# A change to a kernel

A Trainium2 kernel in raw Bass. Each change is traced through the code before it is run; then its result is given, and at the end why.

## The inputs

From the reference program:

~~~python
D_MODEL = 1024
BATCH = 1
SEQ = 256
DEPTH = 1
MEM_LEN = 256
EPS = 1e-6
D_FF = 2816
FFN_RES_WEIGHT = 0.5
CONV_A_WIDTH = D_MODEL
CONV_A_K = 3
SSM_D_INNER = 2 * D_MODEL
SSM_HEAD_DIM = 64
SSM_HEADS = SSM_D_INNER // SSM_HEAD_DIM
SSM_GROUPS = 4
SSM_STATE = 128
SSM_CONV_K = 4
SSM_CHUNK = 128
SSM_CONV_CH = SSM_D_INNER + 2 * SSM_GROUPS * SSM_STATE
XATTN_HEADS = 4
XATTN_HEAD_DIM = D_MODEL // XATTN_HEADS
XATTN_SCALE = 1.0 / math.sqrt(XATTN_HEAD_DIM)
IN_SIZES = (CONV_A_WIDTH, CONV_A_WIDTH, CONV_A_WIDTH,
            SSM_D_INNER, SSM_CONV_CH, SSM_HEADS,
            D_MODEL, D_MODEL)
D_IN_PROJ = sum(IN_SIZES)
IN_SPLITS = tuple(int(v) for v in np.cumsum(IN_SIZES)[:-1])
DEPTH_2 = 2
N_A_LAYERS = DEPTH_2 // 2
N_B_LAYERS = DEPTH_2 - N_A_LAYERS
GDN_HEADS = 6
GDN_DK = 128
GDN_DV = 128
GDN_QK_W = GDN_HEADS * GDN_DK
GDN_V_W = GDN_HEADS * GDN_DV
CONV_K = 4
CHUNK = 64
SWA_HEADS = 12
SWA_KV_HEADS = 2
SWA_DH = 64
SWA_GROUP = SWA_HEADS // SWA_KV_HEADS
def setup_inputs(seed=0):
    out = dict(first_inputs(seed))
    for name, value in second_inputs(seed + 1).items():
        if name != "x":
            out[name + "_2"] = value
    return out
def setup_inputs(seed=0):
    import zlib
    import numpy as np
    out = dict(_drawn_inputs(seed))
    spreads = {}
    factors = {'ffn1_norm': 3.738,
     'ssm_conv_b': 3.065,
     'ssm_d': 6.445,
     'ssm_norm': 4.315,
     'xattn_norm': 8.0,
     'mem_norm': 8.0,
     'ffn2_norm': 6.115,
     'ln_mix_2': 3.074,
     'ln_ffn_2': 2.882,
     'ln_mem_2': 8.0,
     'gdn_norm_2': 5.333,
     'swa_sinks_2': 43.401,
     'ln_kv_2': 8.0}
    for name, (base, spread) in spreads.items():
        noise = np.random.default_rng([zlib.crc32(name.encode()), seed]).standard_normal(out[name].shape)
        drawn = base * np.exp(spread * noise) if base else spread * noise
        out[name] = jnp.asarray(drawn.astype(out[name].dtype))
    for name, factor in factors.items():
        out[name] = (out[name] * factor).astype(out[name].dtype)
    return out
~~~

## The kernel

This version passes the check below. Parts that the changes do not touch are left out, as marked.

~~~python
from contextlib import ExitStack
import numpy as np
import concourse.bass as bass
from concourse import mybir
F32 = mybir.dt.float32
F32R = mybir.dt.float32r
I32 = mybir.dt.int32
ALU = mybir.AluOpType
ACT = mybir.ActivationFunctionType
AX = mybir.AxisListType
P = 128
S = 256
# ... lines 13 to 62 left out
NHG = 8
# ... lines 64 to 79 left out
LEVELS = [1, 2, 4, 8, 16, 32, 64]
# ... lines 81 to 121 left out
def build(nc, x_in, mem_in, mem2_in, pos_in, w_in, par_in, ident_in, ones_in, tri_in, lvl_in, rope_in,
          band_in, out):
    ctx = ExitStack()
    with ctx:
        at = [(nc.sbuf_base + 31) // 32 * 32]
        names = [0]
        def place(name, shape, dt, kb):
            names[0] += 1
            return nc.alloc_sbuf_tensor_at(f"{name}_{names[0]}", shape, dt, offset=at[0] + int(kb * 1024))
# ... lines 131 to 136 left out
        HB = 88
        h_hi = place("h_hi", [P, FT, S], F32R, HB)
        h_lo = place("h_lo", [P, FT, S], F32R, HB + 22)
        WB = HB + 44
        CB = WB + 68
        ident = place("ident", [P, P], F32, CB)
# ... lines 143 to 147 left out
        cols = place("cols", [P, 4, 32], F32, CB + 6.5)
# ... lines 149 to 169 left out
        xbc = place("xbc", [P, 24, S], F32, WB)
        z = place("z", [P, 2, 2048], F32, WB + 24)
        sgb = place("sgb", [P, 2, D], F32, WB + 48)
        rows = [place("rows", [P, S], F32, WB + 48 + i) for i in range(8)]
        x_dt = place("x_dt", [P, 4, 2, 512], F32, HB)
# ... lines 175 to 181 stand in the diff
        v_n = place("v_n", [P, 2, D], F32, WB + 56)
        q_t = place("q_t", [P, KT, S], F32, WB)
        pr = [place("pr", [P, 2, S], F32, WB + 20 + 2 * i) for i in range(4)]
        pr_m = [place("pr_m", [P, 2, S], F32, WB + kb_) for kb_ in (20, 22, 64, 66)]
# ... lines 186 to 196 left out
        l2sq = [place("l2sq", [P, 2, S], F32, WB + 20 + 2 * i) for i in range(4)]
# ... lines 198 to 201 left out
        ones_at = place("ones_at", [P, 76], F32, CB + 7.3125)
# ... lines 203 to 234 left out
        bank = [ctx.enter_context(nc.psum_tensor(f"bank{i}", [P, 2, S], F32)) for i in range(8)]
        NB = 4
# ... lines 237 to 246 left out
        unit_done, unit_free = sem("unit_done"), sem("unit_free")
        s0_done, acc_part, x_up, x_turned, x_in_done = sem("s0_done"), sem("acc_part"), sem("x_up"), sem("x_turned"), sem("x_in_done")
        n_sq, n_sd, n_rs, n_xn, n_t, n_hi, n_lo = [sem(f"norm_{s}") for s in ("sq", "sd", "rs", "xn", "t", "hi", "lo")]
# ... lines 250 to 256 stand in the diff
                  "go_sum", "go_root", "go_rs", "go_hi", "rope_tab", "rope_sin", "rope_t", "gain_diag", "out_made", "out_rest",
                  "out_done"):
            sem(s)
        W = sems
        def bank_of(u):
            return bank[5 + u % 3]
# ... lines 263 to 285 left out
        def y_bank(g, c):
            return bank[4 + 2 * (g % 2) + c]
# ... lines 288 to 293 left out
        GDN_STEPS = ["zero", "bias"] + ROW_STEPS + ["bexp", "bone", "brec"]
# ... lines 295 to 297 left out
                eng.wait_ge(s, i)
            make().then_inc(s, 1)
        def unit_of(stage, what, i):
# ... lines 301 to 306 stand in the diff
            return unit_of(stage, "O", o)
        def run(steps):
            for _ in steps:
# ... lines 310 to 312 left out
        def stat(q, i):
            return small[:, 8 * q + 2 * (i % 4):8 * q + 2 * (i % 4) + 2]
        def flat(b):
            return b[:].rearrange("p a c -> p (a c)")
        def quads(b, n=4):
            return b[:].rearrange("p a (k c) -> p (a k) c", k=2)[:, 0:n, :]
# ... lines 319 to 322 left out
        def _(sp):
            for q, (c, h) in enumerate(PIECES):
# ... lines 325 to 327 left out
                if q == 4:
                    sp.dma_start(ident[:], ident_in).then_inc(W["loaded_const"], 16)
# ... lines 330 to 341 left out
        def _(pool):
            def lows(a, n):
                for q in range(a, n):
                    pool.wait_ge(hi_made, q + 1)
                    nc.gpsimd.tensor_tensor(w_lo[:, q % RAW, :], raw[:, q % RAW, :],
                                            w_hi[:, q % HI, :].bitcast(F32), ALU.subtract).then_inc(split_done, 1)
            def group_rstd(g):
                a = slice(2 * g, 2 * g + 2)
                pool.wait_ge(W["g_sq"], 2 * g + 2)
                nc.gpsimd.tensor_scalar(ostat[:, 1, a], ostat[:, 0, a], 1.0 / 512, EPS, ALU.mult, ALU.add).then_inc(W["g_ms"], 1)
                pool.wait_ge(W["g_ms"], g + 1)
                nc.gpsimd.tensor_tensor(ostat[:, 2, a], ostat[:, 1, a], minus_half[:], ALU.pow).then_inc(W["g_rs"], 1)
# ... lines 354 to 370 left out
            pool.wait_ge(W["half_set"], 1)
# ... lines 372 to 375 left out
            for n in range(3):
                pool.wait_ge(W["gexp"], n + 1)
                nc.gpsimd.tensor_tensor(gdec[:, 2 * n:2 * n + 2, :], gdec[:, 2 * n:2 * n + 2, :],
                                        tri[:].unsqueeze(1).to_broadcast([P, 2, 384]), ALU.mult).then_inc(W["gdecay"], 1)
# ... lines 380 to 382 left out
        def _(pe):
            mm = nc.tensor.matmul
            def row_stage(name, hi, lo, ready=None, tiles=2, sub=None, halves=(0, 1)):
                j0, n = sub or (0, NUM[name])
                for j in range(j0, j0 + n):
# ... lines 388 to 392 left out
                    for h in halves:
                        q = P0[name] + 2 * j + h
                        pe.wait_ge(split_done, q + 1)
                        for t in range(tiles):
                            for k in range(4):
# ... lines 398 to 401 left out
                                first, last = h == 0 and t == 0 and k == 0, h == 1 and t == tiles - 1 and k == 3
# ... lines 403 to 587 left out
            def attention(stage, q_of, k_of, v_of, probs, pt):
                heads, per, h0 = HEADS[stage], PER[stage], HEAD0[stage]
                def scores(i):
                    b = bank[i % 4]
                    if i >= 4:
                        pe.wait_ge(W["at_exp"], h0 + i - 3)
# ... lines 594 to 603 left out
                    m.then_inc(W["at_score"], 1)
# ... lines 605 to 673 left out
            pair_stage("short_out", h_hi, h_lo, lambda s, kt: pe.wait_ge(W["short_lo"], kt // 2 + 1))
# ... lines 675 to 682 left out
            for j in range(12):
                row_stage("xbc", u_hi, u_lo, sub=(j, 1))
                if j == 6:
                    b = start_unit(U0["cols"])
                    pe.wait_ge(W["row_step"], len(ROW_STEPS))
                    for c in range(2):
                        nc.tensor.transpose(b[:, 0, 32 * c:32 * c + 32], rows[6][0:32, c * P:c * P + P], ident[0:32, 0:32])
                        m = nc.tensor.transpose(b[:, 0, 64 + 32 * c:96 + 32 * c], rows[7][0:32, c * P:c * P + P], ident[0:32, 0:32])
# ... lines 691 to 695 left out
            def y_heads(hg):
                g = hg // 2
                if hg == 0:
# ... lines 699 to 724 stand in the diff
                    pe.wait_ge(W["g_n"], 2 * g + c + 1)
                    for t in range(4):
                        m = nc.tensor.transpose(quads(y_bank(g, c))[:, t, :], z[:, c, 512 * g + P * t:512 * g + P * t + P], ident[:])
                    m.then_inc(W["y_t"], 1)
            half("z", 0, 0)
            pe.wait_ge(W["conv_act"], 12)
            def scores(g):
                b = start_unit(U0["cb"] + g)
                mm(b[:, 0, :], xbc[:, 16 + g, 0:P], xbc[:, 20 + g, :], start=True, stop=True)
                mm(b[:, 1, 0:P], xbc[:, 16 + g, P:S], xbc[:, 20 + g, P:S], start=True, stop=True).then_inc(unit_done, 1)
# ... lines 735 to 760 left out
            def merged_turn(s):
                i = 2 * s
                pe.wait_ge(W["merged"], 2 * s + 2)
                for d in range(2):
# ... lines 765 to 767 left out
                    m.then_inc(W["mg_t"], 1)
            acc_stage("ssm_out", lambda q: pe.wait_ge(W["y_lo"], 8 if q >= 12 else 6), None, lambda: merged_turn(0),
# ... lines 770 to 775 left out
            proj_stage("mix", u_hi, u_lo, lambda s, kt: pe.wait_ge(W["m_lo"], 2 * s + kt // 4 + 1))
# ... lines 777 to 803 left out
            pair_stage("mem2v", um_hi, um_lo, sub=[(0, 1)])
            row_stage("ba", u_hi, u_lo, both_ready("mix_a"), tiles=1)
            for j in range(9):
# ... lines 807 to 818 stand in the diff
                for t in range(2):
                    m = mm(b[:, t, :], pick[:, (0 if stage == "gc" else 6) + 2 * n + t, :], rows_[:], start=True, stop=True)
                m.then_inc(unit_done, 1)
            b = start_unit(U0["bacols"])
            pe.wait_ge(W["g_step"], len(GDN_STEPS))
            for c in range(2):
                m = nc.tensor.transpose(b[:, 0, 64 * c:64 * c + 38], grow[6][0:38, c * P:c * P + P], ident[0:38, 0:38])
# ... lines 826 to 845 left out
            def extra(kind, n):
# ... lines 847 to 850 left out
                if kind == "vb":
# ... lines 852 to 854 left out
                    for h in range(3):
                        m = nc.tensor.transpose(quads(b)[:, h, :], qkv[:, 12 + h0 + h, c * P:c * P + P], ident[:])
                else:
                    mm(b[:, 0, :], qkv[:, 6 + n, 0:P], qkv[:, n, :], start=True, stop=True)
                    m = mm(b[:, 1, 0:P], qkv[:, 6 + n, P:S], qkv[:, n, P:S], start=True, stop=True)
# ... lines 860 to 868 stand in the diff
                    m = mm(b[:, c, :], mq[p0:p0 + 64, i // 2, c * P:c * P + P], mk[0][p0:p0 + 64, i // 2, :], start=True, stop=True)
                m.then_inc(W["at_score"], 1)
            def memory_turn(i):
                b = start_unit(tail_unit(f"T{i}"))
                pe.wait_ge(W["at_p"], m0 + i + 1)
                for c in range(2):
                    for mc in range(2):
                        m = nc.tensor.transpose(b[:, mc, c * P:c * P + P], pr_m[i][:, c, mc * P:mc * P + P], ident[:])
# ... lines 877 to 901 left out
            for li, lev in enumerate(LEVELS):
                last = li == len(LEVELS) - 1
# ... lines 904 to 941 left out
            def six(stage, ready, fn):
                for n in range(2):
# ... lines 944 to 946 left out
                    for h in range(3):
                        m = fn(bb[:, h, :], 3 * n + h)
# ... lines 949 to 955 stand in the diff
                    m = mm(quads(b)[:, t, :], a_t[:, h, c * P:c * P + P], vn[0][:, h, :], start=True, stop=c == 0)
                    if c:
                        m = mm(quads(b)[:, t, :], a_t[:, h, S:384], vn[1][:, h, :], start=False, stop=True)
                m.then_inc(W["o_made"], 1)
            def rule_turn(n):
                b = start_unit(tail_unit(f"N{n}"))
                pe.wait_ge(W["o_used"], n + 1)
                for t in range(3):
                    m = nc.tensor.transpose(quads(b)[:, t, :], og[:, n, t, :], ident[:])
                m.then_inc(unit_done, 1)
            def half_tiles(s, kts):
                for kt in kts:
# ... lines 968 to 972 left out
                    first, last = kt == 0, kt == (5 if s else 7)
                    mm(b, u_hi[:, kt, a], w_hi[:, q % HI:q % HI + 2, c], start=first, stop=False)
                    mm(b, u_hi[:, kt, a], w_lo[:, q % RAW:q % RAW + 2, c], start=False, stop=False)
                    m = mm(b, u_lo[:, kt, a], w_hi[:, q % HI:q % HI + 2, c], start=False, stop=last)
                    if last and s == 0:
                        m.then_inc(acc_part, 1)
                    if s and kt in (3, 5):
                        m.then_inc(piece_done, 2)
# ... lines 981 to 987 stand in the diff
            rule_out(1)
            six("v1", U0["lv"] + 1, lambda o, h: mm(o, fullY[:, 6 + h, :], r1[:, h, :], start=True, stop=True))
# ... lines 990 to 1032 left out
            def scores(i):
                b = score_banks[i % 3]
                if i >= 3:
                    pe.wait_ge(W["at_exp"], h2 + i - 2)
# ... lines 1037 to 1051 left out
                m.then_inc(W["at_score"], 1)
# ... lines 1053 to 1060 left out
            def heads_out(o):
                b = start_unit(att2_unit("O", o))
                pe.wait_ge(unit_free, att2_unit("T", 2 * o + 1) + 1)
                for t in range(2):
                    h = 2 * o + t
                    for mc in range(2):
                        p0 = P if h >= 4 and mc else 0
# ... lines 1068 to 1126 left out
        def _(act):
            fn = nc.scalar.activation
            def col(name, i=0, p0=0, p1=P):
                return par[p0:p1, PC[name] + i:PC[name] + i + 1]
# ... lines 1131 to 1183 left out
            def ffn(f, early, before_down=None, beside=None):
                name, norm = f"ffn{f}_up", f"ffn{f}"
                def gate(j, s):
# ... lines 1187 to 1193 left out
                    fn(act_g[j % 2][:, s, :], bank[FB[r % 3]][:, 0, :], ACT.Silu,
                       scale=stat_of(norm, "rstd")[:, s:s + 1]).then_inc(W["ffn_act"], 1)
# ... lines 1196 to 1251 left out
            for kt in range(KT):
                if kt % 4 == 0:
                    act.wait_ge(W[f"loaded_x{kt // 4}"], 16)
                fn(u_hi[:, kt, :], xf[:, kt, :], ACT.Identity, scale=col("ffn1_norm", kt)).then_inc(n_hi, 2)
# ... lines 1256 to 1278 left out
            for p in range(2):
                a = P0["gate_a"] + 4 * p
                after(a + 1)
                for s in range(2):
# ... lines 1283 to 1286 left out
                    fn(y_a[:, s, 512 * p:512 * p + 512], flat(bank[(G0["gate_a"] + 2 * p + s) % 4]), ACT.Sigmoid).then_inc(row_free, 1)
# ... lines 1288 to 1303 left out
            def conv(stage, wname, bname, dst, k, n, then=lambda j: None):
                def first(j):
# ... lines 1306 to 1324 left out
            def bc_load(hg):
                src = acs_dram[4 * hg:4 * hg + 4, :].rearrange("h s -> (h s)").rearrange("(o n) -> o n", o=1)
                act.dma_start(bc[hg % 2][:].rearrange("p h s -> p (h s)"), src.to_broadcast([P, 4 * S])).then_inc(W[f"bc_landed{hg % 2}"], 16)
            def beside(j):
# ... lines 1329 to 1333 left out
                if j == 7:
                    act.wait_ge(W["row_step"], len(ROW_STEPS))
                    act.dma_start(acs_dram, rows[7][0:32, :]).then_inc(W["scratch"], 16)
                if j == 9:
                    act.wait_ge(W["scratch"], 16)
# ... lines 1339 to 1344 left out
            def evict(name, p, dst):
                for s in range(2):
# ... lines 1347 to 1350 left out
                    i = fn(dst[:, s, 512 * p:512 * p + 512], flat(bank[(G0[name] + 2 * p + s) % 4]), ACT.Tanh, scale=0.5)
                    if name == "z":
                        i.then_inc(W["z_tanh"], 1)
                    else:
                        i.then_inc(row_free, 1)
            def decays(hg):
                d = dec[hg % 3]
                act.wait_ge(W[f"bc_landed{hg % 2}"], 16 * (hg // 2 + 1))
# ... lines 1359 to 1375 stand in the diff
                    act.wait_ge(W["y_gated"], i + 1)
                    fn(flat(y_bank(g, c)), z[:, c, 512 * g:512 * g + 512], ACT.Square, accum_out=ostat[:, 0, i:i + 1]).then_inc(W["g_sq"], 1)
            def y_hi(g):
                for c in range(2):
                    act.wait_ge(W["y_t"], 2 * g + c + 1)
                    for t in range(4):
                        m = fn(h_hi[:, 4 * g + t, c * P:c * P + P], quads(y_bank(g, c))[:, t, :], ACT.Identity, scale=col("ssm_norm", 4 * g + t))
                    m.then_inc(W["y_hi"], 1)
            q0 = P0["z"]
            after(q0 + 1)
            decays(0)
            after(q0 + 3)
# ... lines 1388 to 1399 stand in the diff
                act.wait_ge(W["y_mm"], k + 1)
                if k % 2:
                    y_square(k // 2)
                if k + 3 < NHG:
# ... lines 1404 to 1425 left out
            def merged_hi(s):
                for d in range(2):
                    i = 2 * s + d
                    act.wait_ge(W["mg_t"], i + 1)
                    fn(four(u_hi, d, s), quads(bank[4 + i]), ACT.Copy).then_inc(W["m_hi"], 1)
# ... lines 1431 to 1456 left out
            def mem2_sums(j):
                if j == 5:
                    mem_squares(1, sq_main)
                if j == 10:
                    for n in range(2):
                        act.wait_ge(unit_done, U0["gfin"] + n + 1)
                        fn(gfin[:, 512 * n:512 * n + 512], flat(bank_of(U0["gfin"] + n)), ACT.Copy, scale=float(P)).then_inc(unit_free, 1)
# ... lines 1464 to 1483 left out
            def l2(j):
                r, steps = grow, GDN_STEPS
                if j == 1:
                    chain(act, W["g_step"], steps, "exp", lambda: fn(r[2][0:6, :], r[1][0:6, :], ACT.Exp, scale=-1.0))
                if j == 2:
                    chain(act, W["g_step"], steps, "ln", lambda: fn(r[3][0:6, :], r[1][0:6, :], ACT.Ln))
                if j == 5:
                    chain(act, W["g_step"], steps, "bexp", lambda: fn(r[6][32:38, :], r[4][32:38, :], ACT.Exp, scale=-1.0))
                n = j - 1
                if 0 <= n < 6:
                    if n >= 4:
                        act.wait_ge(W["gl_sum"], n - 3)
# ... lines 1496 to 1502 stand in the diff
            chain(act, W["g_step"], GDN_STEPS, "alog", lambda: fn(grow[5][0:6, 0:1], col("gdn_a_log", 0, 0, 6), ACT.Exp))
            conv("qkv", "gdn_conv", None, qkv, 4, 9, l2)
            def gate(j):
                act.wait_ge(piece_done, done("gz", j + 1))
                fn(gz[:, :, S * j:S * j + S], bank[(G0["gz"] + j) % 4 if j < 2 else NB][:], ACT.Silu).then_inc(row_free, 1)
            for n in range(3):
                act.wait_ge(W["gseg"], n + 1)
                fn(gdec[:, 2 * n:2 * n + 2, :], gdec[:, 2 * n:2 * n + 2, :], ACT.Exp).then_inc(W["gexp"], 1)
# ... lines 1511 to 1513 left out
            after(P0["gz"] + 3)
            gate(1)
# ... lines 1516 to 1522 stand in the diff
                u = tail_unit(f"O{o}")
                act.wait_ge(unit_done, u + 1)
                fn(u_hi[:, 6 + o, :], bank_of(u)[:, 0, :], ACT.Copy).then_inc(W["at_hi"], 1)
            for n in range(4):
                c, h0, b = n // 2, 3 * (n % 2), quads(bank[EXTRA_BANK["vb", n]])
                act.wait_ge(W["ex_done"], n + 1)
                for h in range(3):
                    at_beta = 64 * c + 32 + h0 + h
                    m = fn(vb[:, c, h0 + h, :], b[:, h, :], ACT.Copy, scale=cols[:].rearrange("p a h -> p (a h)")[:, at_beta:at_beta + 1])
# ... lines 1532 to 1535 left out
            for n in range(3):
                act.wait_ge(unit_done, U0["inv64"] + n + 1)
                fn(iQ[64:P, 4 * n:4 * n + 4, :], bank_of(U0["inv64"] + n)[64:P, 0, :].rearrange("p (k c) -> p k c", c=64), ACT.Copy).then_inc(W["lev_q"], 1)
# ... lines 1539 to 1542 left out
            def o_square(n):
# ... lines 1544 to 1546 left out
                fn(osq[n % 2][:], quads(o_bank(n), 3), ACT.Square).then_inc(W["go_sq"], 1)
# ... lines 1548 to 1550 left out
            def o_hi(n):
                u, c, g = tail_unit(f"N{n}"), n // 2, n % 2
                act.wait_ge(unit_done, u + 1)
                fn(u_hi[:, 3 * g:3 * g + 3, c * P:c * P + P], quads(bank_of(u), 3), ACT.Identity, scale=col("gdn_norm")).then_inc(W["go_hi"], 1)
# ... lines 1555 to 1609 left out
            def out_hi(o):
                u = att2_unit("O", o)
                act.wait_ge(unit_done, u + 1)
                fn(h_hi[:, out_tile("att2", o), :], bank_of(u)[:, 0, :], ACT.Copy).then_inc(W["at_hi"], 1)
            after(P0["q1"] + 1)
            for i in range(16):
# ... lines 1616 to 1624 left out
                m.then_inc(W["at_exp"], 1)
# ... lines 1626 to 1655 left out
        def _(dve):
            v = nc.vector
            def col(name, i=0, p0=0, p1=P):
                return par[p0:p1, PC[name] + i:PC[name] + i + 1]
# ... lines 1660 to 1784 left out
            def attention(stage, scale, probs, pt):
                heads, per, h0 = HEADS[stage], PER[stage], HEAD0[stage]
                seq = att_seq(len(heads), per)
                def row_max(i):
                    dve.wait_ge(W["at_score"], h0 + i + 1)
                    v.tensor_reduce(stat(0, i), bank[i % 4][:], AX.X, ALU.max).then_inc(W["at_row"], 1)
                    dve.wait_ge(W["at_row"], h0 + i + 1)
                    if heads[i] == "s":
                        v.tensor_scalar(stat(1, i), stat(0, i), small[:, 44 + i:45 + i], -scale, ALU.max, ALU.mult).then_inc(W["at_max"], 1)
                    else:
                        v.tensor_scalar(stat(1, i), stat(0, i), -scale, None, ALU.mult).then_inc(W["at_max"], 1)
                def normalise(i):
                    p = probs[i % 4]
                    dve.wait_ge(W["at_exp"], h0 + i + 1)
# ... lines 1799 to 1804 left out
                def evacuate(n):
# ... lines 1806 to 1811 left out
                    else:
# ... lines 1813 to 1818 left out
                        v.tensor_tensor(lo, o, hi.bitcast(F32), ALU.subtract).then_inc(unit_free, 1)
# ... lines 1820 to 1837 left out
            for kt in range(KT):
                dve.wait_ge(n_hi, 2 * kt + 2)
                v.scalar_tensor_tensor(out=u_lo[:, kt, :], in0=xf[:, kt, :], scalar=col("ffn1_norm", kt), in1=u_hi[:, kt, :].bitcast(F32),
                                       op0=ALU.mult, op1=ALU.subtract).then_inc(n_lo, 2)
            dve.wait_ge(W["loaded_const"], 48)
            for s in range(2):
                for d in range(2):
                    dve.wait_ge(x_turned, 2 * s + d + 1)
                    v.tensor_copy(x[:, s, 512 * d:512 * d + 512], flat(bank[4 + 2 * s + d])).then_inc(x_in_done, 1)
# ... lines 1847 to 1873 left out
            for j in range(4):
# ... lines 1875 to 1878 left out
                v.tensor_tensor(h_lo[:, a, :], cc[:, a, :], h_hi[:, a, :].bitcast(F32), ALU.subtract).then_inc(W["short_lo"], 1)
            for p in range(2):
                for s in range(2):
# ... lines 1882 to 1886 left out
                    v.tensor_tensor(y_a[:, s, a], y_a[:, s, a], flat(bank[(G0["short_out"] + 2 * p + s) % 4]), ALU.mult).then_inc(row_free, 1)
            dve.wait_ge(piece_done, done("dt"))
            v.tensor_scalar(rows[0][0:32, :], bank[G0["dt"] % 4][0:32, 0, :], col("dt_bias", 0, 0, 32), None, ALU.add).then_inc(row_free, 1)
            dve.wait_ge(row_free, G0["dt"] + 1)
            widths = row_chain(W["row_step"], ROW_STEPS, rows, 32, 6, 7, 1.0)
            SHARE = [1, 1, 3, 3, 4]
            def beside(j):
                if j < 5:
                    for _ in range(SHARE[j]):
                        next(widths)
                if j == 6:
                    u = U0["cols"]
                    dve.wait_ge(unit_done, u + 1)
                    v.tensor_copy(cols[:].rearrange("p a h -> p (a h)"), bank_of(u)[:, 0, 0:P]).then_inc(unit_free, 1)
                    dve.wait_ge(unit_free, u + 1)
                if 7 <= j < 11:
                    i = j - 7
                    for c in range(2):
                        u = U0["xn"] + 2 * i + c
                        dve.wait_ge(unit_done, u + 1)
                        v.tensor_tensor(x_dt[:, i, c, :].rearrange("p (h c) -> p h c", c=64),
                                        flat(bank_of(u)).rearrange("p (h c) -> p h c", c=64),
# ... lines 1909 to 1927 stand in the diff
                    dve.wait_ge(W["z_tanh"], 2 * p + c + 1)
                    v.scalar_tensor_tensor(out=a, in0=a, scalar=1.0, in1=flat(bank[(G0["z"] + 2 * p + c) % 4]),
                                           op0=ALU.add, op1=ALU.mult).then_inc(row_free, 1)
            def y_gate(g):
                dve.wait_ge(W["y_mm"], 2 * g + 2)
                a = slice(512 * g, 512 * g + 512)
                for c in range(2):
                    v.scalar_tensor_tensor(out=z[:, c, a], in0=z[:, c, a], scalar=0.5, in1=flat(y_bank(g, c)),
                                           op0=ALU.mult, op1=ALU.mult).then_inc(W["y_gated"], 1)
            def y_norm(g):
                b = slice(512 * g, 512 * g + 512)
                dve.wait_ge(W["g_rs"], g + 1)
                for c in range(2):
                    v.tensor_scalar(z[:, c, b], z[:, c, b], ostat[:, 2, 2 * g + c:2 * g + c + 1], None, ALU.mult).then_inc(W["g_n"], 1)
            def y_lo(g):
                for c in range(2):
                    dve.wait_ge(W["y_hi"], 2 * g + c + 1)
                    a = slice(c * P, c * P + P)
                    for t in range(4):
# ... lines 1947 to 1953 stand in the diff
                v.tensor_tensor(cbm[:, g, :], flat(bank_of(u))[:, 0:384], tri[:], ALU.mult).then_inc(unit_free, 1)
# ... lines 1955 to 1967 stand in the diff
            decay_in(2)
# ... lines 1969 to 1976 stand in the diff
                    decay_in(k + 3)
                if k in (2, 4):
                    swish(k // 2 + 1)
                    dve.wait_ge(row_free, G0["z"] + k + 4)
                if k % 2 == 0 and k >= 2:
                    y_lo(k // 2 - 1)
            y_norm(3)
            y_lo(3)
# ... lines 1985 to 1988 left out
            def merge(s, d):
# ... lines 1990 to 1992 left out
                v.scalar_tensor_tensor(out=b, in0=sgb[:, s, a], scalar=1.0, in1=b, op0=ALU.add, op1=ALU.mult).then_inc(W["mg_part"], 1)
                dve.wait_ge(W["mg_part"], i + 1)
                v.scalar_tensor_tensor(out=y_a[:, s, a], in0=b, scalar=0.5, in1=y_a[:, s, a], op0=ALU.mult, op1=ALU.add).then_inc(W["merged"], 1)
            def merged_lo(i):
                s, d = i // 2, i % 2
                dve.wait_ge(W["m_hi"], i + 1)
                v.tensor_tensor(four(u_lo, d, s), quads(bank[4 + i]), four(u_hi, d, s).bitcast(F32), ALU.subtract).then_inc(W["m_lo"], 1)
# ... lines 2000 to 2014 left out
            def values(p):
                for s in range(2):
# ... lines 2017 to 2020 left out
                    v.tensor_copy(v_n[:, s, 512 * p:512 * p + 512], flat(bank[(G0["mem_v"] + 2 * p + s) % 4])).then_inc(row_free, 1)
# ... lines 2022 to 2071 left out
            v.memset(ones_at[:], 0.0).then_inc(W["picks"], 1)
            dve.wait_ge(W["picks"], 1)
            v.memset(ones_at[:, 37:38], 1.0).then_inc(W["picks"], 1)
# ... lines 2075 to 2099 left out
            cf = cols[:].rearrange("p a h -> p (a h)")
            v.tensor_copy(cf[:, 0:P].rearrange("p (k c) -> p k c", c=64)[:, :, 0:38],
                          bank_of(u)[:, 0, 0:P].rearrange("p (k c) -> p k c", c=64)[:, :, 0:38]).then_inc(unit_free, 1)
            dve.wait_ge(unit_free, U0["bacols"] + 1)
            for n in range(3):
# ... lines 2105 to 2107 left out
                for t in range(2):
                    hh = 2 * n + t
# ... lines 2110 to 2114 left out
            def scaled(stage, n):
# ... lines 2116 to 2118 left out
                v.tensor_tensor(kb[:, 2 * n:2 * n + 2, :], qkv[:, a, :], bank_of(u)[:], ALU.mult).then_inc(unit_free, 1)
# ... lines 2120 to 2126 left out
            v.tensor_copy(lcol[:, :, 0:38], bank_of(u)[:, 0, 0:P].rearrange("p (k c) -> p k c", c=64)[:, :, 0:38]).then_inc(unit_free, 1)
# ... lines 2128 to 2136 left out
            v.tensor_copy(masks[:].rearrange("p n c -> p (n c)"), flat(bank_of(u))[:, 0:384]).then_inc(unit_free, 1)
            v.tensor_copy(eye[0:64, :], ident[0:64, 0:64])
            v.tensor_copy(eye[64:P, :], ident[64:P, 64:P]).then_inc(W["eye_set"], 1)
            for h in range(6):
# ... lines 2141 to 2143 left out
                decayed(lt, flat(bank_of(u)), h).then_inc(unit_free, 1)
            def extra(n):
                dve.wait_ge(W["ex_done"], 4 + n + 1)
                decayed(a_t, flat(bank[EXTRA_BANK["at", n]]), n).then_inc(W["ex_free"], 1)
# ... lines 2148 to 2154 stand in the diff
                dve.wait_ge(W["at_exp"], m0 + i + 1)
                den_step(lambda: v.reciprocal(stat(5, i), stat(2, i)))
                for c in range(2):
                    m = v.tensor_scalar(pr_m[i][:, c, :], pr_m[i][:, c, :], stat(5, i)[:, c:c + 1], None, ALU.mult)
                m.then_inc(W["at_p"], 1)
            def memory_copy(i):
                u = tail_unit(f"T{i}")
                dve.wait_ge(unit_done, u + 1)
                v.tensor_copy(pt_s[i][:], bank_of(u)[:]).then_inc(unit_free, 1)
            def memory_lo(o):
                dve.wait_ge(W["at_hi"], OUT0["matt0"] + o + 1)
                v.tensor_tensor(u_lo[:, 6 + o, :], bank_of(tail_unit(f"O{o}"))[:, 0, :], u_hi[:, 6 + o, :].bitcast(F32),
                                ALU.subtract).then_inc(unit_free, 1)
            for li, lev in enumerate(LEVELS):
                last = li == len(LEVELS) - 1
                u0 = U0[f"inv{lev}"]
                for n in range(3):
                    if not last:
                        dve.wait_ge(unit_done, u0 + n + 1)
                        v.tensor_tensor(iQ[:, 4 * n:4 * n + 4, :], bank_of(u0 + n)[:, 0, :].rearrange("p (k c) -> p k c", c=64),
                                        masks[:, li:li + 1, :].to_broadcast([P, 4, 64]), ALU.mult).then_inc(W["lev_q"], 1)
# ... lines 2176 to 2184 left out
                for n in range(3):
# ... lines 2186 to 2190 left out
                    else:
                        now = iYX[:, :, a, :] if li else eye[:].unsqueeze(1).unsqueeze(1).to_broadcast([P, 2, 4, 64])
                        v.tensor_tensor(iYX[:, :, a, :], now, b, ALU.subtract).then_inc(unit_free, 1)
# ... lines 2194 to 2197 left out
            def copied(stage, dst):
                for n in range(2):
                    u = U0[stage] + n
                    dve.wait_ge(unit_done, u + 1)
                    v.tensor_copy(dst[:, 3 * n:3 * n + 3, :], quads(bank_of(u), 3)).then_inc(unit_free, 1)
            copied("v0", vn[0])
            memory_probs(2)
            for n in range(2):
                u = U0["lv"] + n
                dve.wait_ge(unit_done, u + 1)
                v.tensor_tensor(r1[:, 3 * n:3 * n + 3, :], vb[:, 1, 3 * n:3 * n + 3, :], quads(bank_of(u), 3), ALU.subtract).then_inc(unit_free, 1)
            memory_probs(3)
            copied("v1", vn[1])
            def o_sum(n):
                dve.wait_ge(W["go_sq"], n + 1)
                a = slice(3 * n, 3 * n + 3)
                v.tensor_reduce(ostat[:, 0, a], osq[n % 2][:], AX.X, ALU.add).then_inc(W["go_sum"], 1)
# ... lines 2215 to 2229 left out
            def o_lo(n):
# ... lines 2231 to 2233 left out
                v.scalar_tensor_tensor(out=u_lo[:, 3 * g:3 * g + 3, a], in0=quads(bank_of(u), 3), scalar=col("gdn_norm"),
                                       in1=u_hi[:, 3 * g:3 * g + 3, a].bitcast(F32), op0=ALU.mult, op1=ALU.subtract).then_inc(unit_free, 1)
# ... lines 2236 to 2332 left out
                    v.tensor_reduce(stat(0, i), b[:], AX.X, ALU.max).then_inc(W["at_row"], 1)
                else:
                    v.tensor_reduce(stat(0, i)[:, 0:1], b[:, 0, 0:P], AX.X, ALU.max)
                    v.tensor_reduce(stat(0, i)[:, 1:2], b[:, 1, :], AX.X, ALU.max).then_inc(W["at_row"], 1)
# ... lines 2337 to 2430 left out
    return np.eye(P, dtype=np.float32), np.full((P, P), 1.0 / P, np.float32), tri, lvl, rot, inv, band
# ... lines 2432 to 2445 left out
def kernel(**inputs):
# ... lines 2447 to 2449 left out
    ident, ones, tri, lvl, rot, inv, band = _constants()
# ... lines 2451 to 2504 left out
~~~

## The check

Each version is built for the chip and then run in the instruction-level simulator with its race detector on. The run must end, and the outputs must be finite and agree with the reference within bounds. A version can fail by a data race, a semaphore race, a deadlock, NaN or inf, wrong values, a read of memory that it has not written, or a refusal by the build. The simulator fills memory that was never written with NaN and refuses most reads of bytes that still belong to an earlier tile.

## Change 1, to the kernel above

~~~diff
--- before.py
+++ after.py
@@ -175,7 +175,6 @@
         cbm = place("cbm", [P, 4, 384], F32, HB + 16)
         bc = [place("bc", [P, 4, S], F32, HB + 30 + 4 * i) for i in range(2)]
         dec = [place("dec", [P, 4, 384], F32, kb_) for kb_ in (HB + 38, WB + 56, WB + 62)]
-        diag_d = place("diag_d", [P, 16, P], F32, WB + 16)
         mm_hi = place("mm_hi", [P, KT, S], F32R, WB + 24)
         mm_lo = place("mm_lo", [P, KT, S], F32R, WB + 32)
         k_t = place("k_t", [P, KT, S], F32, WB + 16)
@@ -250,7 +249,7 @@
         m_sq, m_sum, m_sd, m_rs, m_t, mem_hi, mem_lo = [sem(f"mem_{s}") for s in ("sq", "sum", "sd", "rs", "t", "hi", "lo")]
         for s in ("loaded_x0", "loaded_x1", "loaded_par", "loaded_const", "loaded_mem", "loaded_mem2", "loaded_lvl", "loaded_pos", "loaded_band",
                   "still_set", "first_low", "ffn_act", "ffn_t", "ffn_hi", "ffn_lo", "short_act", "short_cv", "conv_tap", "conv_first", "conv_act", "short_hi",
-                  "short_lo", "row_step", "scratch", "bc_landed0", "bc_landed1", "seg", "seg_exp", "decay", "skip_diag", "y_mm", "y_gated",
+                  "short_lo", "row_step", "scratch", "bc_landed0", "bc_landed1", "seg_exp", "decay", "skip_x", "y_mm", "y_gated",
                   "g_sq", "g_ms", "g_rs", "z_tanh", "seg_raw", "half_set", "g_n", "y_t", "y_hi", "y_lo", "mg_part", "merged", "mg_t", "m_hi", "m_lo", "at_score",
                   "at_max", "at_row", "at_exp", "at_den", "at_p", "at_hi", "sink_up", "band_up", "at_rec", "rope_cs", "zeroed", "mem_heads", "s_step", "gl_sq", "gl_sum",
                   "gl_root", "gl_rs", "picks", "pick_zero", "g_step", "gseg", "ex_done", "ex_free", "gexp", "gdecay", "lev_q", "full_zero", "full_diag", "vb_made", "eye_set", "o_eps", "go_ms", "mem_tree", "o_made", "o_used", "go_sq",
@@ -301,6 +300,8 @@
             return U0[stage] + att_seq(len(HEADS[stage]), PER[stage]).index((what, i))
         def tail_unit(name):
             return U0["tail"] + TAIL.index(name)
+        def memory_bank(i):
+            return bank[(3, 4, 3, 0)[i]]
         def o_bank(n):
             return bank[(2, 3, 1, 0)[n]]
         def out_unit(stage, o):
@@ -699,26 +700,26 @@
                     pe.wait_ge(unit_free, U0["xatt"])
                 if hg % 2 == 0 and g >= 2:
                     pe.wait_ge(W["y_lo"], 2 * g - 2)
+                if hg % 2 == 0:
+                    pe.wait_ge(W["skip_x"], g + 1)
+                    for c in range(2):
+                        for t in range(4):
+                            mm(quads(y_bank(g, c))[:, t, :], xbc[:, 4 * g + t, c * P:c * P + P], ident[:], is_transpose=True,
+                               start=t == 0, stop=False, skip_group_check=True)
                 pe.wait_ge(W["decay"], hg + 1)
-                pe.wait_ge(W["skip_diag"], hg + 1)
                 for hh in range(4):
                     o = slice(256 * (hg % 2) + 64 * hh, 256 * (hg % 2) + 64 * hh + 64)
                     b0, b1, d = flat(y_bank(g, 0)), flat(y_bank(g, 1)), dec[hg % 3]
-                    first = hg % 2 == 0 and hh == 0
+                    last = hg % 2 == 1 and hh == 3
                     for p0 in (0, 64):
                         a = slice(p0, p0 + 64)
-                        mm(b0[a, o], d[:, hh, p0:p0 + 64], x_dt[:, g, 0, o], start=first, stop=False, skip_group_check=True)
+                        mm(b0[a, o], d[:, hh, p0:p0 + 64], x_dt[:, g, 0, o], start=False, stop=last, skip_group_check=True)
                     for p0 in (0, 64):
                         a = slice(p0, p0 + 64)
-                        mm(b1[a, o], d[:, hh, P + p0:P + p0 + 64], x_dt[:, g, 0, o], start=first, stop=False, skip_group_check=True)
+                        mm(b1[a, o], d[:, hh, P + p0:P + p0 + 64], x_dt[:, g, 0, o], start=False, stop=False, skip_group_check=True)
                     for p0 in (0, 64):
                         a = slice(p0, p0 + 64)
-                        mm(b1[a, o], d[:, hh, S + p0:S + p0 + 64], x_dt[:, g, 1, o], start=False, stop=False, skip_group_check=True)
-                for t in range(2):
-                    for c in range(2):
-                        o = slice(256 * (hg % 2) + P * t, 256 * (hg % 2) + P * t + P)
-                        m = mm(flat(y_bank(g, c))[:, o], xbc[:, 2 * hg + t, c * P:c * P + P], diag_d[:, 2 * hg + t, :], start=False,
-                               stop=hg % 2 == 1 and t == 1, skip_group_check=True)
+                        m = mm(b1[a, o], d[:, hh, S + p0:S + p0 + 64], x_dt[:, g, 1, o], start=False, stop=last, skip_group_check=True)
                 m.then_inc(W["y_mm"], 1)
             def y_turn(g):
                 for c in range(2):
@@ -807,12 +808,14 @@
                 row_stage("qkv", u_hi, u_lo, sub=(j, 1))
                 if j == 2:
                     pe.wait_ge(W["picks"], 2)
-                if 2 <= j < 8:
-                    n = j - 2
-                    pe.wait_ge(W["gl_sq"], n + 1)
+                if 5 <= j < 8:
+                    n = j - 5
+                    pe.wait_ge(W["gl_sq"], n + 4)
                     for t in range(2):
-                        r = 2 * n + t + (26 if n >= 3 else 0)
-                        m = mm(bank[NB][0:38, 0, :], ones_at[:, 37 - r:75 - r], l2sq[n % 4][:, t, :], start=r == 0, stop=r == 37)
+                        r = 2 * n + t
+                        for g in range(2):
+                            m = mm(bank[NB][32 * g:32 * g + 32, 0, :], ones_at[:, 37 - r:69 - r], l2sq[(n + 3 * g) % 4][:, t, :],
+                                   start=r == 0, stop=r == 5)
                     m.then_inc(W["gl_sum"], 1)
             def spread(stage, n, rows_):
                 b = start_unit(U0[stage] + n)
@@ -860,9 +863,9 @@
                 m.then_inc(W["ex_done"], 1)
             m0 = HEAD0["matt0"]
             def memory_scores(i):
-                b, p0 = bank[3 + i % 2], 64 * (i % 2)
+                b, p0 = memory_bank(i), 64 * (i % 2)
                 if i >= 2:
-                    pe.wait_ge(W["at_exp"], m0 + i - 1)
+                    pe.wait_ge(W["at_exp"], m0 + 1)
                 else:
                     pe.wait_ge(W["ex_free"], 6)
                 for c in range(2):
@@ -949,7 +952,7 @@
                     m.then_inc(unit_done, 1)
             def rule_out(n):
                 b, c, g = o_bank(n), n // 2, n % 2
-                pe.wait_ge(W["at_exp"], m0 + 3)
+                pe.wait_ge(W["at_exp"], m0 + (4 if n == 3 else 3))
                 pe.wait_ge(unit_free, U0["v1" if c else "v0"] + g + 1)
                 for t in range(3):
                     h = 3 * g + t
@@ -981,7 +984,7 @@
             pe.wait_ge(W["full_zero"], 1)
             pe.wait_ge(W["full_diag"], 1)
             six("v0", U0["v0"] - 1, lambda o, h: mm(o, fullY[:, h, :], vb[:, 0, h, :], start=True, stop=True))
-            pe.wait_ge(W["at_exp"], m0 + 4)
+            pe.wait_ge(W["at_exp"], m0 + 2)
             gate(2, 0)
             six("lv", U0["v0"] + 1, lambda o, h: mm(o, lt[:, h, P:S], vn[0][:, h, :], start=True, stop=True))
             rule_out(0)
@@ -1359,17 +1362,17 @@
                 if hg >= 3:
                     act.wait_ge(W["y_mm"], hg - 2)
                 for hh in range(4):
-                    fn(d[:, hh, P:S], bc[hg % 2][:, hh, P:S], ACT.Exp, bias=cols[:, 2, 4 * hg + hh:4 * hg + hh + 1], scale=-1.0)
-                act.wait_ge(W["seg"], hg + 1)
-                ends = d[:].rearrange("p h (b c) -> p h b c", c=P)[:, :, 0:3:2, :]
-                fn(ends, ends, ACT.Exp).then_inc(W["seg_exp"], 1)
+                    h = 4 * hg + hh
+                    fn(d[:, hh, 0:S], bc[hg % 2][:, hh, :], ACT.Exp, bias=cols[:, 2, h:h + 1], scale=-1.0)
+                    m = fn(d[:, hh, S:384], bc[hg % 2][:, hh, P:S], ACT.Exp, bias=cols[:, 3, h:h + 1], scale=-1.0)
+                m.then_inc(W["seg_exp"], 1)
                 if hg + 2 < NHG:
                     act.wait_ge(W["seg_exp"], hg + 1)
                     bc_load(hg + 2)
-            def skip(hg):
-                for t in (2 * hg, 2 * hg + 1):
-                    m = fn(diag_d[:, t, :], ident[:], ACT.Identity, scale=col("ssm_d", t))
-                m.then_inc(W["skip_diag"], 1)
+            def skip(g):
+                for t in range(4 * g, 4 * g + 4):
+                    m = fn(xbc[:, t, :], xbc[:, t, :], ACT.Identity, scale=col("ssm_d", t))
+                m.then_inc(W["skip_x"], 1)
             def y_square(g):
                 for c in range(2):
                     i = 2 * g + c
@@ -1388,12 +1391,12 @@
             act.wait_ge(unit_done, U0["xatt"])
             evict("z", 0, z)
             decays(1)
-            for hg in range(4):
-                skip(hg)
+            for g in range(2):
+                skip(g)
             after(q0 + 5)
             decays(2)
-            for hg in range(4, NHG):
-                skip(hg)
+            for g in range(2, 4):
+                skip(g)
             after(q0 + 7)
             evict("z", 1, z)
             for k in range(8):
@@ -1496,7 +1499,7 @@
                     act.wait_ge(W["conv_act"], 12 + n + 1)
                     fn(l2sq[n % 4][:], qkv[:, 2 * n:2 * n + 2, :], ACT.Square).then_inc(W["gl_sq"], 1)
                 if j == 7:
-                    act.wait_ge(W["gl_sum"], 6)
+                    act.wait_ge(W["gl_sum"], 3)
                     fn(lrow[0:38, :], bank[NB][0:38, 0, :], ACT.Sqrt, bias=col("eps", 0, 0, 38)).then_inc(W["gl_root"], 1)
             after(P0["ba"] - 1)
             act.wait_ge(row_free, G0["ba"] + 1)
@@ -1516,7 +1519,7 @@
             def memory_exp(i):
                 act.wait_ge(W["at_max"], HEAD0["matt0"] + i + 1)
                 for c in range(2):
-                    m = fn(pr_m[i][:, c, :], bank[3 + i % 2][:, c, :], ACT.Exp, bias=stat(1, i)[:, c:c + 1], scale=0.125,
+                    m = fn(pr_m[i][:, c, :], memory_bank(i)[:, c, :], ACT.Exp, bias=stat(1, i)[:, c:c + 1], scale=0.125,
                            accum_out=stat(2, i)[:, c:c + 1])
                 m.then_inc(W["at_exp"], 1)
             def memory_hi(o):
@@ -1909,19 +1912,10 @@
                                         cols[:, c, 8 * i:8 * i + 8].unsqueeze(2).to_broadcast([P, 8, 64]), ALU.mult).then_inc(unit_free, 1)
             cnt = taps("xbc", "ssm_conv", xbc, 4, 12, 0, beside)
             v.memset(minus_half[:], -0.5).then_inc(W["half_set"], 1)
-            def seg(hg):
-                d, h = dec[hg % 3], slice(4 * hg, 4 * hg + 4)
-                dve.wait_ge(W[f"bc_landed{hg % 2}"], 16 * (hg // 2 + 1))
-                if hg >= 3:
-                    dve.wait_ge(W["y_mm"], hg - 2)
-                ends = d[:].rearrange("p h (b c) -> p h b c", c=P)[:, :, 0:3:2, :]
-                v.tensor_tensor(ends, cols[:, 2:4, h].rearrange("p c h -> p h c").unsqueeze(3).to_broadcast([P, 4, 2, P]),
-                                bc[hg % 2][:].rearrange("p h (c i) -> p h c i", c=2), ALU.subtract).then_inc(W["seg_raw"], 1)
-                dve.wait_ge(W["seg_raw"], hg + 1)
-                v.tensor_scalar(ends, ends, 0.0, None, ALU.min).then_inc(W["seg"], 1)
             def decay_in(hg):
                 dve.wait_ge(W["seg_exp"], hg + 1)
-                v.tensor_tensor(dec[hg % 3][:], dec[hg % 3][:], cbm[:, hg // 2:hg // 2 + 1, :].to_broadcast([P, 4, 384]), ALU.mult).then_inc(W["decay"], 1)
+                v.scalar_tensor_tensor(out=dec[hg % 3][:], in0=dec[hg % 3][:], scalar=1.0,
+                                       in1=cbm[:, hg // 2:hg // 2 + 1, :].to_broadcast([P, 4, 384]), op0=ALU.min, op1=ALU.mult).then_inc(W["decay"], 1)
             def swish(p):
                 for c in range(2):
                     a = z[:, c, 512 * p:512 * p + 512]
@@ -1947,7 +1941,6 @@
                         m = v.scalar_tensor_tensor(out=h_lo[:, 4 * g + t, a], in0=quads(y_bank(g, c))[:, t, :], scalar=col("ssm_norm", 4 * g + t),
                                                    in1=h_hi[:, 4 * g + t, a].bitcast(F32), op0=ALU.mult, op1=ALU.subtract)
                     m.then_inc(W["y_lo"], 1)
-            seg(0)
             def masked(g):
                 u = U0["cb"] + g
                 dve.wait_ge(unit_done, u + 1)
@@ -1955,13 +1948,11 @@
             masked(0)
             masked(1)
             masked(2)
-            seg(1)
             masked(3)
             dve.wait_ge(unit_free, U0["xatt"])
             decay_in(0)
             swish(0)
             dve.wait_ge(row_free, G0["z"] + 2)
-            seg(2)
             decay_in(1)
             swish(1)
             dve.wait_ge(row_free, G0["z"] + 4)
@@ -1969,8 +1960,6 @@
             for k in range(8):
                 if k % 2:
                     y_gate(k // 2)
-                if k + 3 < NHG:
-                    seg(k + 3)
                 if k % 2 and k < 7:
                     y_norm(k // 2)
                 if k + 3 < NHG:
@@ -2148,7 +2137,7 @@
             m0 = HEAD0["matt0"]
             def memory_max(i):
                 dve.wait_ge(W["at_score"], m0 + i + 1)
-                v.tensor_reduce(stat(0, i), bank[3 + i % 2][:], AX.X, ALU.max).then_inc(W["at_row"], 1)
+                v.tensor_reduce(stat(0, i), memory_bank(i)[:], AX.X, ALU.max).then_inc(W["at_row"], 1)
                 dve.wait_ge(W["at_row"], m0 + i + 1)
                 v.tensor_scalar(stat(1, i), stat(0, i), -0.125, None, ALU.mult).then_inc(W["at_max"], 1)
             def memory_probs(i):
~~~

### Trace

1. The diff in order.
- Drops `diag_d` (8 KiB at WB+16), adds no buffer.
- Semaphores: `seg` and `skip_diag` go, `skip_x` comes.
- `memory_bank(i)`: banks 3, 4, 3, 0.
- `y_heads`: four transposes per chunk of `xbc` open each `y_bank`; the diagonal matmuls go; `start`/`stop` move.
- PE sums for `gl_sum`: three trips at j = 5..7, two 32-row outputs in `bank[NB]`.
- `memory_scores`, `rule_out` and the wait before `gate(2, 0)`: new `at_exp` thresholds.
- ACT `decays` fills all of `dec`; `skip(g)` scales `xbc` in place.
- ACT waits `gl_sum` 3 instead of 6; `memory_exp` and `memory_max` take the new banks.
- DVE: `seg` is removed, and `decay_in` clamps by `ALU.min` with 1.0.

2. Could in-place scaling spoil another reader of `xbc`? `xbc[:, 0..15]` is also the source for `x_dt`, through units `U0["xn"] + 2 * i + c`. ACT reaches `skip(0)` after `act.wait_ge(unit_done, U0["xatt"])`. DVE waits `unit_free` at the same count after `masked(3)`, whose units are `cb`; this places the `xn` and `cb` units below `xatt`. The transposes have therefore completed when the scaling starts. The scores read tiles 16..23, and skip touches only 0..15 (g=3: 12..15). The original convolution writes were ordered by `conv_act` 12 before those PE units, so the ACT read is ordered too.

3. Does `skip_x` count correctly? `skip(0)` and `skip(1)` give 1 and 2, then 3 and 4. PE waits `g + 1`: 1, 2, 3, 4 for hg = 0, 2, 4, 6. Each increment is on the fourth tile of an in-order engine. The calls stand where the old ones stood, and groups 0,1 cover the same heads as old `skip` 0..3, so no new waiting cycle appears. That closes it.

4. Do the written bits make the transposes a valid base? For g=0, c=0, bank 4: t=0 has `start=True`, clearing the bank over all four quadrants, and fills columns 0..127. t=1..3 use `start=False` on clear bits and overwrite columns 128..511. The Trainium skill's PSUM page states that an fp32 transpose sets the bits, unlike a 2-byte one; input, identity and output are F32. The head matmuls then have `start=False` everywhere and add. Chunk 1 does the same in bank 5. No head matmul has a second start, so nothing clears the base.

5. Is the skip term the same number? Before: `xbc` tile transposed times diag of `ssm_d` column t. Now each channel partition is scaled by the same column, and transposed into columns 128t..128t+127. Old tile `2*hg+t` at offset 256*(hg%2)+128t gives the same placement: hg=1, t=1 is tile 3 at 384. Equal.

6. Is the y bank free at the earlier write? For hg=0, `unit_free` at `xatt` comes first; for g=2, `y_lo` 2 precedes the transposes and covers both chunks of g=0 in banks 4 and 5; for g=3, `y_lo` 4 covers g=1. `y_mm` increments on the final b1 matmul at hh=3; matmuls complete in program order, so b0 is covered as well. Stop falls at hg odd, hh=3. The remaining columns get no stop flag of their own; the skill says the flag has no observable effect. Closed.

7. Does `dec` keep its values and ordering? `d[:, hh, 0:S]` is exp(cols2 − bc) over both chunks and `d[:, hh, S:384]` is exp(cols3 − bc[P:S]), the same three blocks. `cols` 0..3 came from one DVE copy, and ACT already read block 2 before the old `seg` wait, so column block 3 is equally ordered. For hg=3, ACT waits `y_mm` 1, so PE has finished dec[0]; hg=7 waits 5, ending hg=4's use of dec[1]. DVE writes only after `seg_exp` hg+1, PE reads after `decay` hg+1.

8. Removing `seg` drops DVE waits on `bc_landed`, `y_mm` and `seg_raw`. Its reads of `bc` go too; the remaining reader is ACT, which waits `bc_landed` and waits `seg_exp` hg+1 before reloading that buffer. `seg_exp` increments on the last head's second exp. No orphan read is printed.

9. Can the unclamped exponential harm? In a non-causal corner, cols − bc is positive and may overflow to +inf. `decay_in` computes min(value, 1.0) first, then multiplies by `cbm`, zero there by `tri`. inf becomes 1, then 0; no inf·0 arises. Causal entries stay at most 1 apart from rounding. Whether any exponent passes 88 depends on dt and A in left-out lines; even then the inf ends within `dec`. A residual doubt remains only if a transient inf is itself refused.

10. The l2 sums. Row r=2n+t: slice `ones_at[:, 37-r:69-r]` has its one at column r; group g puts it on row 32g+r. Old rows were 0..5 and 32..37, matching n=3 with r=6+26=32. The lowest slice starts at 32 and the highest ends at 69 of 76. Outputs at partitions 0 and 32 are separate quadrants, so each `start` at r=0 clears its own. `lrow` reads 0:38, all written.

11. `l2sq` reuse: n=0 uses buffers 0 and 3 after `gl_sq` 4. ACT square 4 into buffer 0 waits `gl_sum` 1, square 5 into buffer 1 waits 2. PE n=1 uses buffers 1 and 0 after `gl_sq` 5; n=2 uses 2 and 1 after 6. ACT l2(4) makes square 3 without waiting, PE j=5 follows, ACT l2(5), PE j=6, ACT l2(6), PE j=7, and l2(7) gets `gl_sum` 3. No cycle: each ACT step needs only a tile PE issued before its own wait.

12. Memory banks. Score 2 reuses bank 3 after `at_exp` m0+1, which is exp 0, itself behind max 0. Score 3 goes to bank 0: gz, vb or extra contents there? The A products are covered by `ex_free` 6; `gate(1)` precedes the memory exponentials in ACT's printed order. The call sites and `EXTRA_BANK` are left out, so the vb part cannot be checked further.

13. `gate(2, 0)` writes bank 4 (`NB`); its last memory tenant is score 1, ended by m0+2. `rule_out(1)` on bank 3 waits m0+3, ending score 2. `rule_out(3)` on bank 0 waits m0+4, ending score 3. Rules 0 and 2 use banks 2 and 1. All thresholds fit.

14. Forecast: a pass. The riskiest new access is the in-place scaling of `xbc` followed by its accumulating transpose; `unit_done` at `xatt` and `skip_x` close the ordering, and the single `start` at t=0 closes the accumulation. Doubt remains over a transient inf and bank 0's hidden earlier tenants.

Verdict before the run: it passes the check (chance of passing: 79 in 100).

### Result

The version produced NaN or inf.

~~~text
NonfiniteError: dt.float32@bc_61_109_set+256:[[1024, 128], [1, 256]]_acted has 1288 nonfinite elements, 3.9306640625%
~~~

## Trying a fix

Step 9 named this risk: the transient inf is refused. The `bc` view at +256, 256 wide, is head hh = 1 in the `d[:, hh, 0:S]` exponential; 1288 of 32768 results overflow before `ALU.min`. Clamping must precede `ACT.Exp`: max(`bc`, `cols`), computed by DVE, bounds every exponent at zero.

~~~diff
--- before.py
+++ after.py
@@ -1362,8 +1362,9 @@
                 if hg >= 3:
                     act.wait_ge(W["y_mm"], hg - 2)
+                act.wait_ge(W["seg_raw"], hg + 1)
                 for hh in range(4):
                     h = 4 * hg + hh
-                    fn(d[:, hh, 0:S], bc[hg % 2][:, hh, :], ACT.Exp, bias=cols[:, 2, h:h + 1], scale=-1.0)
-                    m = fn(d[:, hh, S:384], bc[hg % 2][:, hh, P:S], ACT.Exp, bias=cols[:, 3, h:h + 1], scale=-1.0)
+                    fn(d[:, hh, 0:S], d[:, hh, 0:S], ACT.Exp, bias=cols[:, 2, h:h + 1], scale=-1.0)
+                    m = fn(d[:, hh, S:384], d[:, hh, S:384], ACT.Exp, bias=cols[:, 3, h:h + 1], scale=-1.0)
                 m.then_inc(W["seg_exp"], 1)
                 if hg + 2 < NHG:
@@ -1913,4 +1914,12 @@
             cnt = taps("xbc", "ssm_conv", xbc, 4, 12, 0, beside)
             v.memset(minus_half[:], -0.5).then_inc(W["half_set"], 1)
+            def seg(hg):
+                d, h = dec[hg % 3], slice(4 * hg, 4 * hg + 4)
+                dve.wait_ge(W[f"bc_landed{hg % 2}"], 16 * (hg // 2 + 1))
+                if hg >= 3:
+                    dve.wait_ge(W["y_mm"], hg - 2)
+                v.tensor_tensor(d[:, :, 0:S], bc[hg % 2][:], cols[:, 2, h].unsqueeze(2).to_broadcast([P, 4, S]), ALU.max)
+                v.tensor_tensor(d[:, :, S:384], bc[hg % 2][:, :, P:S], cols[:, 3, h].unsqueeze(2).to_broadcast([P, 4, P]),
+                                ALU.max).then_inc(W["seg_raw"], 1)
             def decay_in(hg):
                 dve.wait_ge(W["seg_exp"], hg + 1)
@@ -1946,7 +1955,9 @@
                 dve.wait_ge(unit_done, u + 1)
                 v.tensor_tensor(cbm[:, g, :], flat(bank_of(u))[:, 0:384], tri[:], ALU.mult).then_inc(unit_free, 1)
+            seg(0)
             masked(0)
             masked(1)
             masked(2)
+            seg(1)
             masked(3)
             dve.wait_ge(unit_free, U0["xatt"])
@@ -1954,4 +1965,5 @@
             swish(0)
             dve.wait_ge(row_free, G0["z"] + 2)
+            seg(2)
             decay_in(1)
             swish(1)
@@ -1961,4 +1973,6 @@
                 if k % 2:
                     y_gate(k // 2)
+                if k + 3 < NHG:
+                    seg(k + 3)
                 if k % 2 and k < 7:
                     y_norm(k // 2)
~~~

Every exponent becomes `cols` minus a maximum that is at least `cols`, so it is at most zero and no inf arises. The calls stand where the old `seg` calls stood, with the same waits on `bc_landed` and `y_mm`, and `seg_raw` already exists, so neither space nor a new cycle is at stake. The `bc` reload stays behind `seg_raw` through `seg_exp`. The chief remaining risk is a second fault hidden so far, in bank 0's earlier tenants or the transpose base. Chance of passing: 82 in 100.

The patched version passed the check.

The run confirms that limiting the exponent ahead of `ACT.Exp` removes the reported inf; the patched version was not run on a chip. Bank 0 and the transpose base, the forecast's named risks, raised no fault. The patch gives up part of the change: two DVE instructions per head group return, and `ACT.Exp` waits for them. Columns P:S needed no maximum, and the `ALU.min` left in `decay_in` is now redundant. No hunk was tested alone.

## Why change 1 failed

The rule comes from the printed check and the message: no inf may come out of an activation such as `ACT.Exp` on the way, even where a later mask discards it. Before the change, `v.tensor_scalar(ends, ends, 0.0, None, ALU.min)` limited both diagonal blocks ahead of `ACT.Exp`.

Harm on a chip is unlikely (not run): the later min would turn a large or infinite value into 1, the very value that the patched exp(0) gives. The patch therefore satisfies the check; it is not shown to change a result that the kernel uses.

The trace in hindsight. Step 9 reached the place but did not settle it. It followed the value through `ALU.min` to a finite product and left "a transient inf" as a residual doubt. The printed check lists "NaN or inf" among the failures without limiting it to the outputs, so the end value inside `dec` did not settle the matter.

The removed lines showed the danger: the clamp took `ends`, blocks 0 and 2, while the block that cannot be acausal, `d[:, hh, P:S]`, went straight into `ACT.Exp`.

Step 7 said the new code yields "the same three blocks"; two of them had lost their clamp before the exponential. Step 8 listed the waits that left with `seg` but not the clamp that left with it. Step 14 ranked the in-place `xbc` scaling as the riskiest access and kept the exponential only as a remaining doubt.

To carry over. When a change moves a clamp from before an exponential to after it, check the largest unclamped exponent, masked corners included, and judge the exponential's own output if the check refuses inf in intermediate results.
